# A change to a kernel

A Trainium2 kernel in raw Bass. Each change is traced through the code before it is run; then its result is given, and at the end why.

## The inputs

From the reference program:

~~~python
D_MODEL = 2048
BATCH = 1
SEQ = 256
DEPTH = 1
MEM_LEN = 256
MLA_HEADS = 8
MLA_NOPE_DIM = 128
MLA_ROPE_DIM = 64
MLA_QK_DIM = MLA_NOPE_DIM + MLA_ROPE_DIM
MLA_V_DIM = 128
MLA_Q_RANK = 512
MLA_KV_RANK = 256
SB_HEADS = 8
SB_HEAD_DIM = 128
MLA_OUT = MLA_HEADS * MLA_V_DIM
SB_OUT = SB_HEADS * SB_HEAD_DIM
D_MIX = MLA_OUT + SB_OUT
IN_SPLITS = (MLA_Q_RANK,
             MLA_Q_RANK + MLA_KV_RANK,
             MLA_Q_RANK + MLA_KV_RANK + MLA_ROPE_DIM,
             MLA_Q_RANK + MLA_KV_RANK + MLA_ROPE_DIM + SB_OUT,
             MLA_Q_RANK + MLA_KV_RANK + MLA_ROPE_DIM + 2 * SB_OUT)
IN_COLS = MLA_Q_RANK + MLA_KV_RANK + MLA_ROPE_DIM + 3 * SB_OUT
MEM_HEADS = 4
MEM_HEAD_DIM = 128
N_GROUPS = 4
EXPERTS_PER_GROUP = 8
N_EXPERTS = N_GROUPS * EXPERTS_PER_GROUP
TOP_K = 2
D_EXPERT = 512
Q_BLOCK = 128
ROPE_THETA = 10000.0
EPS = 1e-6
kernel_name = "hymba_mla_stickbreaking_hiermoe_block"
~~~

The reference program's inputs, by name, type and shape:

~~~text
x: float32 [1, 256, 2048]
mem: float32 [1, 256, 2048]
positions: int32 [1, 256]
norm_mix: float32 [1, 2048]
w_in: float32 [1, 2048, 3904]
norm_q_lat: float32 [1, 512]
w_q_b: float32 [1, 512, 1536]
norm_kv_lat: float32 [1, 256]
w_kv_b: float32 [1, 256, 2048]
norm_mla_out: float32 [1, 1024]
norm_sb_out: float32 [1, 1024]
w_out: float32 [1, 2048, 2048]
norm_mem_x: float32 [1, 2048]
norm_mem_src: float32 [1, 2048]
w_mem_q: float32 [1, 2048, 512]
w_mem_kv: float32 [1, 2048, 1024]
w_mem_o: float32 [1, 512, 2048]
norm_ffn: float32 [1, 2048]
w_group: float32 [1, 2048, 4]
b_group: float32 [1, 4]
w_expert_router: float32 [1, 2048, 32]
b_expert: float32 [1, 32]
w_gate: float32 [1, 32, 2048, 512]
w_up: float32 [1, 32, 2048, 512]
w_down: float32 [1, 32, 512, 2048]
norm_final: float32 [2048]
~~~

## The kernel

This version passes the check below. Parts that the changes do not touch are left out, as marked.

~~~python
from contextlib import ExitStack
import concourse.bass as bass
from concourse import mybir
F32 = mybir.dt.float32
F32R = mybir.dt.float32r
I32 = mybir.dt.int32
U32 = mybir.dt.uint32
ALU = mybir.AluOpType
ACT = mybir.ActivationFunctionType
AX = mybir.AxisListType.X
P = 128
SEQ, D = 256, 2048
TT = SEQ // P
KD = D // P
Q_RANK, KV_RANK, ROPE = 512, 256, 64
HEADS, HD = 8, 128
MEM_HEADS = 4
GROUPS, PER_GROUP = 4, 8
EXPERTS = GROUPS * PER_GROUP
FE = 512
# ... lines 21 to 26 stand in the diff
PASS_ROWS = EXPERTS * SLOTS
EPS = 1e-6
# ... lines 29 to 31 left out
RING = 4
BY_GAIN = 3
LAST_BANKS = [[0, 1, 2, 3], [5, 6, 4, 7]]
X_PARTS = 4
OUT_IN_HEAD = {4: (0,), 5: (1,), 6: (2,), 7: (3, 4)}
MIX_TURNS = [(2,), (3, 4), (5,), (6,), (7,), (), (), ()]
UK = 2
UN = 512
Q_LAT, KV_LAT, SB_Q, SB_K, SB_V, Q_PE, Q_NOPE, K_NOPE, V_MLA = 0, 1, 2, 4, 6, 8, 9, 11, 13
MEM_K, MEM_V, W_OUT, MEM_Q, MEM_O, CHUNKS = 15, 16, 17, 25, 26, 30
def chunk_tiles(c):
    if Q_PE <= c < K_NOPE:
        return Q_RANK // P
    if K_NOPE <= c < MEM_K:
        return KV_RANK // P
    if W_OUT <= c < MEM_Q:
        return HEADS
    return MEM_HEADS if c >= MEM_O else KD
def chunk_cols(c):
    return KV_RANK + ROPE if c == KV_LAT else UN
UNITS = []
# ... lines 53 to 57 left out
POS = {unit: n for n, unit in enumerate(UNITS)}
START = [POS[(c, 0)] for c in range(CHUNKS)]
# ... lines 60 to 65 stand in the diff
STANDING = [Q_NOPE, Q_NOPE + 1, K_NOPE, K_NOPE + 1]
BY_VECTOR = list(range(W_OUT, MEM_Q)) + list(range(MEM_O, CHUNKS))
# ... lines 68 to 73 left out
SPLIT_K = dict(SPLITS)
# ... lines 75 to 81 left out
def layer(nc, x, mem, positions, norm_mix, w_in, norm_q_lat, w_q_b, norm_kv_lat, w_kv_b,
# ... lines 83 to 87 left out
    def S(name):
        if name not in sems:
            sems[name] = ctx.enter_context(nc.semaphore(name))
        return sems[name]
    with ctx:
        base = nc.sbuf_base + (-nc.sbuf_base) % 64
        at = [base]
        limit = nc.sbuf_usable_end
        def place(name, shape, dt=F32, offset=None):
            size = 4
            for s in shape[1:]:
                size *= s
            if offset is None:
                offset = at[0]
                at[0] += size + (-size) % 64
            assert offset + size <= limit, (name, offset + size, limit)
            return nc.alloc_sbuf_tensor_at(name, shape, dt, offset=offset)
        x_res = place("x_res", [P, TT, D])
        a_hi_at = at[0]
        a_hi = place("a_hi", [P, KD, SEQ], F32R)
# ... lines 108 to 111 left out
        w_hi = place("w_hi", [P, RING, UK, UN], F32R)
        w_lo = place("w_lo", [P, RING, UK, UN], F32R)
        nat = place("nat", [P, 2, TT, UN])
# ... lines 115 to 125 left out
        before = sb_mask[:, 0:P]
# ... lines 127 to 130 left out
        sums = place("sums", [P, 16])
        rstd = place("rstd", [P, 16])
        rope_cs = place("rope_cs", [P, 2, TT, ROPE // 2])
        small = place("small", [P, 64])
        hot_0 = place("hot_0", [P, TT, SLOTS])
        minus_half = place("minus_half", [P, TT])
# ... lines 137 to 143 stand in the diff
        qsb_t = place("qsb_t", [P, HEADS, SEQ])
        ksb_t = place("ksb_t", [P, HEADS, SEQ])
# ... lines 146 to 159 left out
        mem_junk = place("mem_junk", [P, D], offset=km_at)
        mem_sb = place("mem_sb", [P, TT, D], offset=o_at)
# ... lines 162 to 167 left out
        down = place("down", [P, NJ, D], offset=a_hi_at)
        at[0] = max(at[0], e_at + 5 * 16 * 1024)
# ... lines 170 to 185 left out
        memo_lo = place("memo_lo", [P, MEM_HEADS, SEQ], F32R, offset=w_at + 52 * 1024)
# ... lines 187 to 189 left out
        junk2 = place("junk2", [P, UN], offset=sb_mask_at + 512)
# ... lines 191 to 195 left out
        both = place("both", [P, 36], offset=end_at + 7616)
        xe = place("xe", [P, KD, SLOTS], offset=end_at)
        xe_raw = place("xe_raw", [P, KD, SLOTS], offset=end_at + 2048)
        y_sb = place("y_sb", [P, UN], offset=end_at + 4096)
# ... lines 200 to 202 left out
        comb_t = place("comb_t", [P, TT, P], offset=mla_mask_at)
        act_t = place("act_t", [P, P], offset=mla_mask_at + 1024)
# ... lines 205 to 214 left out
        ps = [ctx.enter_context(nc.psum_tensor(f"ps{i}", [P, 512], F32)) for i in range(8)]
# ... lines 216 to 243 left out
        def chunk_out(c):
            if c in BY_VECTOR:
                return S("chunk_added"), BY_VECTOR.index(c) + 1
            return S("chunk_copied"), sum(1 for d in range(c + 1) if d not in BY_VECTOR)
# ... lines 248 to 278 left out
        SS_MEM, SS_X, SS_Q, SS_KV, SS_A, SS_B, SS_X1, SS_X2, = range(0, 16, 2)
        block = ctx.enter_context(nc.Block())
        @block.sync
        def _(sp):
# ... lines 283 to 420 left out
            for part, (b, q0, q1) in enumerate(((0, 0, 8), (1, 0, 4), (1, 4, 8))):
                sp.wait_ge(S(f"gu_used{b}"), total_2)
                for m, w in enumerate((w_gate, w_up)):
                    rows = w[0, EXPERTS - 1].rearrange("(p k) f -> p (k f)", k=KD)
                    k0 = b * KD // 2
                    sp.dma_start(gu[1][:, m, k0 + q0:k0 + q1, :].rearrange("p k f -> p (k f)"),
                                 rows[:, (k0 + q0) * FE:(k0 + q1) * FE]).then_inc(
                                     S(f"last_loaded{part}"), 16)
            sp.wait_ge(S("down_used"), total_1)
            for half in range(2):
                cols = slice(half * D // 2, (half + 1) * D // 2)
# ... lines 432 to 438 stand in the diff
            for g, (made, need) in ((0, ("final_scaled", 1)), (2, ("final", 1)),
                                    (1, ("final_scaled", 2)), (3, ("final", 2))):
                sp.wait_ge(S(made), need)
                cols = slice(g * UN, (g + 1) * UN)
                sp.dma_start(out[0, 0:P, cols], x_sum[:, 0, cols]).then_inc(S("stored"), 16)
            for half, (scaled, direct) in enumerate(((BY_GAIN, 3), (BY_GAIN, 5))):
                sp.wait_ge(S("final_scaled"), scaled)
                sp.wait_ge(S("final"), direct)
                cols = slice(half * D // 2, (half + 1) * D // 2)
                sp.dma_start(out[0, P:2 * P, cols], x_sum[:, 1, cols]).then_inc(S("stored"), 16)
            sp.wait_ge(S("stored"), 16 * 6)
        @block.tensor
        def _(pe):
            def split_turn(name, src, k_from=0, k_to=None):
                k0, kn = SPLIT0[name], SPLIT_K[name]
# ... lines 454 to 582 left out
            for n, (c, i) in enumerate(LATENT):
                hi, lo = (cq_hi, cq_lo) if c < K_NOPE else (ckv_hi, ckv_lo)
                if c in STANDING:
                    project_standing(c, i, hi, lo)
                else:
# ... lines 588 to 594 stand in the diff
                if h == 0:
                    pe.wait_ge(*chunk_out(V_MLA + 1))
# ... lines 597 to 692 left out
            pe.wait_ge(*chunk_out(MEM_Q - 1))
            split_turn("memx", x_res, KD - 4, KD)
            project_units(MEM_Q, [3], 0, a2_hi, a2_lo)
            def project_tile(c, i, t, hi, lo):
                kn = chunk_tiles(c)
                u = POS[(c, i)]
                acc = ps[acc_bank(c) + t]
                pe.wait_ge(S("w_rounded"), u + 1)
                pe.wait_ge(S("w_split"), u + 1)
                for j in range(UK):
                    k = i * UK + j
                    xh, xl = hi[:, k, t * P:(t + 1) * P], lo[:, k, t * P:(t + 1) * P]
                    wh, wl = w_hi[:, u % RING, j, :], w_lo[:, u % RING, j, :]
                    pe.matmul(acc[:, :], xh, wh, start=(k == 0), stop=False)
                    pe.matmul(acc[:, :], xh, wl, start=False, stop=False)
                    mm = pe.matmul(acc[:, :], xl, wh, start=False, stop=(k == kn - 1))
# ... lines 709 to 714 stand in the diff
                    mm = pe.transpose(ps[5 + t][:, f * P:(f + 1) * P],
                                      nat[:, 1, t, f * P:(f + 1) * P], ident[:, :])
# ... lines 717 to 763 left out
            project_tile(MEM_O, 1, 0, a_hi, memo_lo).then_inc(S("tile_made"), 1)
# ... lines 765 to 769 left out
            project_tile(MEM_O + 1, 1, 0, a_hi, memo_lo).then_inc(S("tile_made"), 1)
            pe.wait_ge(S("memo_lo"), 2)
# ... lines 772 to 774 left out
            def router_turn(q):
                pe.wait_ge(*chunk_out(MEM_O + q))
                for b in range(2):
                    if q >= 1:
                        pe.wait_ge(S("h_copied"), 4 * q - 2 + 2 * b)
                    for i in range(2):
                        for t in range(TT):
                            k = 4 * q + 2 * b + i
                            mm = pe.transpose(ps[4 + b][:, i * SEQ + t * P:i * SEQ + (t + 1) * P],
                                              x_res[:, t, k * P:(k + 1) * P], ident[:, :])
# ... lines 785 to 792 stand in the diff
                mm.then_inc(S("last_turned"), 1)
            def router_logits(q, tiles=range(TT)):
                for t in tiles:
                    for i in range(4):
                        k = 4 * q + i
                        mm = pe.matmul(ps[6 + t][k % 2 * 64:k % 2 * 64 + 64, 0:P], w_r[:, k, :],
                                       h_t[:, q % 2, i, t * P:(t + 1) * P],
                                       start=(k < 2), stop=(k >= KD - 6))
                mm.then_inc(S("logits"), 1)
# ... lines 802 to 806 left out
            project_units(MEM_O + 2, [1], lo=memo_lo)
            pe.wait_ge(S("h_copied"), 4)
# ... lines 809 to 824 stand in the diff
                pe.matmul(ps[2 + t][:, 0:36], parts[:, t * P:(t + 1) * P], both[:, :], start=True, stop=False)
                pe.wait_ge(S("last_copied"), t + 1)
# ... lines 827 to 832 left out
            pe.wait_ge(S("first_chosen"), 1)
# ... lines 834 to 851 stand in the diff
                pe.matmul(ps[2][:, 0:TT * EXPERTS], before, sel, start=True, stop=False)
# ... lines 853 to 857 left out
            def gather(n):
                pe.wait_ge(S("hot_ready"), n + 1)
                pe.wait_ge(S("xe_ready"), n)
# ... lines 861 to 865 left out
                mm.then_inc(S("gathered"), 1)
            def gate_up(b, side, loads, first=False):
                if b == 0:
                    if first:
                        pe.wait_ge(S("gu_loaded0"), FIRST_GU)
                    elif side == 0:
                        pe.wait_ge(S("gu_loaded0"), 32 * loads + FIRST_GU + 32 * len(REFILL) - 64)
                    else:
# ... lines 874 to 880 stand in the diff
                            ps[5][j * SLOTS:(j + 1) * SLOTS, 0:2 * P].rearrange(
# ... lines 882 to 887 left out
            def combine(t, g):
                rows = slice(g * SLOTS, (g + 1) * SLOTS)
                return pe.matmul(ps[g][:, :], comb_t[rows, t, :], y_sb[rows, :], start=True, stop=True)
            def expert(n, side, loads, m=None):
                for b in range(2):
                    if m is not None:
# ... lines 894 to 897 left out
                        for g in range(NJ):
# ... lines 899 to 905 stand in the diff
                    gate_up(b, side, loads, first=m is None)
# ... lines 907 to 933 left out
            def last_expert(n, m):
# ... lines 935 to 937 left out
                def gate_up_part(part, k0, k1):
                    pe.wait_ge(S(f"last_loaded{part}"), 32)
                    for k in range(k0, k1):
                        for j in range(NJ):
                            mm = pe.matmul(
                                ps[5][j * SLOTS:(j + 1) * SLOTS, 0:2 * P].rearrange(
                                    "s (m f) -> s m f", m=2),
# ... lines 945 to 950 stand in the diff
                        for q in range(2):
                            for b in range(2):
                                rows = slice((2 * q + b) * SLOTS, (2 * q + b + 1) * SLOTS)
                                j, n0 = 2 * jj + b, (2 * half + q) * UN
                                mm = pe.matmul(ps[bank][rows, :], act_t[:, j * SLOTS:(j + 1) * SLOTS],
                                               down[:, j, n0:n0 + UN], start=(jj == 0), stop=(jj == 1))
                    mm.then_inc(S("last_down_made"), 1)
                def combine_half(half, t):
                    for q in range(2):
                        rows = slice(2 * q * SLOTS, 2 * (q + 1) * SLOTS)
                        pe.matmul(ps[LAST_BANKS[t][2 * half + q]][:, :], comb_t[rows, t, :],
                                  y_sb[rows, :], start=(half == 0 or t == 1), stop=True).then_inc(
                                      S("last_combined"), 1)
# ... lines 964 to 995 left out
                down_half(0, 7)
                pe.wait_ge(S("last_y"), 1)
# ... lines 998 to 1009 stand in the diff
                                  max_val=MAX_PASSES * EXPERTS // 2 - 1)
# ... lines 1011 to 1015 left out
        def _(sc):
            done = [0]
            def rounded(upto):
                for u in range(done[0], min(upto, len(UNITS))):
# ... lines 1020 to 1024 left out
                    if u >= RING:
                        sc.wait_ge(S("w_used"), u - RING + 1)
# ... lines 1027 to 1029 left out
            def square(src, acc, junk):
                sc.activation(junk, src, ACT.Square, accum_out=acc).then_inc(S("squared"), 1)
            sq = [0]
# ... lines 1033 to 1067 left out
            def x_squares(q, chunk_junk, tiles=range(TT)):
                for t in tiles:
                    if xsq[0]:
                        sc.wait_ge(S("x_squared"), xsq[0])
                    sc.activation(chunk_junk[:, :], x_res[:, t, q * UN:(q + 1) * UN], ACT.Square,
                                  accum_out=chunk_ss[:, t, q:q + 1]).then_inc(S("x_squared"), 1)
                    xsq[0] += 1
# ... lines 1075 to 1104 left out
            for c in range(Q_LAT, Q_PE):
# ... lines 1106 to 1111 left out
                elif c == KV_LAT:
                    chunk_copy(c, lambda t: c_kv[:, t, :], SS_X)
                    sc.wait_ge(*chunk_out(c))
                    squares_of(c_kv[:, :, 0:KV_RANK], SS_KV, junk[:, 0:KV_RANK])
                    sc.dma_start(mem_sb[:, :, :], mem[0].rearrange("(t p) d -> p t d", p=P)).then_inc(
# ... lines 1117 to 1124 left out
                else:
                    n0 = (c - SB_V) * UN
                    chunk_copy(c, lambda t: v_sb[:, t, n0:n0 + UN], SS_X)
                if c == SB_K:
# ... lines 1129 to 1134 stand in the diff
                    split_head("mem", 16, START[Q_PE], k_from=2 * n, k_to=2 * n + 2)
                if POS[(c, i)] + 1 < DONE[c]:
# ... lines 1137 to 1139 left out
                elif c in STANDING:
                    sc.wait_ge(S("w_used"), DONE[c])
                    for b in range(2):
                        ins = sc.activation(standing_dst(c)[:, 2 * b:2 * b + 2, :].rearrange("p h t -> p (h t)"),
                                            ps[acc_bank(c) + b][:, :], ACT.Copy)
                    ins.then_inc(S("chunk_copied"), 1)
# ... lines 1146 to 1154 stand in the diff
                    sc.wait_ge(S("heads_summed"), h - 1)
                sc.activation((head_sq if h else head_sum)[:, :, :], o_t[:, h:KD:HEADS, :],
                              ACT.Square).then_inc(S("head_squared"), 1)
            for i in range(HEADS + 1):
# ... lines 1159 to 1177 left out
                if i >= 1:
# ... lines 1179 to 1181 left out
                    sc.activation(pt_mla[:, :], ps[4][:, 0:BLK], ACT.Copy).then_inc(
                        S("probs_copied"), 1)
                if i < HEADS:
                    sc.wait_ge(S("mla_max"), h + 1)
                    for t, cols in enumerate((slice(0, P), slice(P, BLK))):
                        ins = sc.activation(p_mla[:, h % 2, cols], p_mla[:, h % 2, cols], ACT.Exp,
                                            bias=row_n[:, h, t:t + 1],
# ... lines 1189 to 1194 stand in the diff
                for n in OUT_IN_HEAD.get(i, ()):
                    out_head(n)
# ... lines 1197 to 1257 left out
            for q in range(1, 4):
                rounded(DONE[MEM_O + q - 1] + RING)
                sc.wait_ge(*chunk_out(MEM_O + q - 1))
                x_squares(q - 1, junk2)
            sc.wait_ge(S("h_turned"), 6)
            sc.wait_ge(S("logits"), 1)
            for i in (2, 3):
                sc.activation(h_t[:, 0, i, :], ps[5][:, i % 2 * SEQ:(i % 2 + 1) * SEQ], ACT.Copy,
# ... lines 1266 to 1277 stand in the diff
            sc.activation(rt[:, 674:676], rt[:, 672:674], ACT.Exp).then_inc(S("second_exp"), 1)
            def expert(n, m=None):
# ... lines 1280 to 1286 left out
                sc.activation(comb_t[:, :, :], ps[6][:, 0:TT * P].rearrange(
                    "p (t a) -> p t a", t=TT), ACT.Copy).then_inc(S("bank6_copied"), 1)
                sc.wait_ge(S("down_used"), n + 1)
                sc.activation(y_sb[:, :], ps[7][:, :], ACT.Copy).then_inc(S("y_copied"), 1)
# ... lines 1291 to 1300 left out
            sc.dma_start(g_row[:, :], norm_final[0:D // 2].rearrange("(a d) -> a d", a=1)).then_inc(
                S("final_row_loaded"), 16)
            for g in range(2):
                sc.wait_ge(S("final_gain_spread"), g + 1)
                sc.activation(g_fin[:, g * UN:(g + 1) * UN], ps[4][:, :], ACT.Copy).then_inc(
# ... lines 1306 to 1308 left out
            sc.activation(comb_t[:, :, :], ps[6][:, 0:TT * P].rearrange("p (t a) -> p t a", t=TT),
                          ACT.Copy).then_inc(S("last_comb_copied"), 1)
# ... lines 1311 to 1313 left out
            def last_y(half, bank):
# ... lines 1315 to 1321 stand in the diff
                sc.activation(squares[:, :], src, ACT.Square, accum_out=chunk_ss[:, t, g:g + 1]
                              ).then_inc(S("final_squared"), 1)
            last_y(0, 7)
            for i, (t, g) in enumerate(((0, 0), (0, 1), (1, 0))):
                sc.wait_ge(S("last_added"), i + 1)
                last_square(i, t, g, x_sum[:, t, g * UN:(g + 1) * UN])
            last_y(1, 0)
            for g in (2, 3):
                sc.wait_ge(S("last_combined"), 3 + g)
                last_square(1 + g, 0, g, ps[LAST_BANKS[0][g]][:, :])
            sc.wait_ge(S("last_added"), 5)
            last_square(5, 1, 2, x_sum[:, 1, 2 * UN:3 * UN])
            for i, (t, g) in enumerate(((0, 0), (0, 1), (1, 0))):
# ... lines 1335 to 1339 left out
        def _(ve):
# ... lines 1341 to 1354 left out
            def split_rest(name, g0, a0=0, hi=a_hi, lo=a_lo, k_from=0, k_to=None):
                k0, kn = SPLIT0[name], SPLIT_K[name]
# ... lines 1357 to 1364 left out
            def out_rest(n):
                p = OUT_PAIRS[n]
                ve.wait_ge(S("out_hi"), 2 * n + 2)
                for i in range(2):
                    k = 2 * p + i
                    ve.scalar_tensor_tensor(
                        out=a_lo[:, k, :], in0=o_t[:, k, :], scalar=g_t[:, 54 + k:55 + k],
                        in1=a_hi[:, k, :], op0=ALU.mult, op1=ALU.subtract).then_inc(S("out_lo"), 1)
            def copy_turned(c):
                dst = None if c == KV_LAT else turned_dst(c)
                for b in range(1 if c == KV_LAT else 2):
                    m = bank0[c] + b
                    ve.wait_ge(S("turned"), m + 1)
                    if c == KV_LAT:
                        ve.wait_ge(S("kpe_cleared"), 1)
                        for side in range(2):
                            rows = slice(side * ROPE, (side + 1) * ROPE)
                            ins = ve.tensor_copy(kpe_t[rows, side, :], ps[turn_bank(m)][rows, 0:SEQ])
                        ins.then_inc(S("turn_copied"), 1)
# ... lines 1384 to 1393 stand in the diff
                    a = rt_a[:, 0, 0:n].rearrange("p (h c) -> p h c", h=heads)
                    b = rt_a[:, 1, 0:n].rearrange("p (h c) -> p h c", h=heads)
                    d = rt_a[:, 2, 0:n].rearrange("p (h c) -> p h c", h=heads)
                    e = rt_a[:, 3, 0:n].rearrange("p (h c) -> p h c", h=heads)
                    ve.tensor_tensor(a, x1(t), cb, ALU.mult)
                    ve.tensor_tensor(b, x2(t), sb, ALU.mult)
                    ve.tensor_tensor(d, x2(t), cb, ALU.mult)
                    link(ve.tensor_tensor(e, x1(t), sb, ALU.mult))
                    ve.tensor_tensor(dst1(t), a, b, ALU.subtract)
                    link(ve.tensor_tensor(dst2(t), d, e, ALU.add))
# ... lines 1404 to 1446 left out
            for c in range(Q_LAT, Q_PE):
# ... lines 1448 to 1450 left out
                if SB_Q <= c - 1 < SB_V:
# ... lines 1452 to 1454 left out
                    if c - 1 == SB_K + 1:
# ... lines 1456 to 1458 left out
                        ve.wait_ge(*chunk_out(KV_LAT))
# ... lines 1460 to 1463 left out
                        ve.tensor_copy(kn[:, :, ROPE:2 * ROPE], kn[:, :, 0:ROPE]).then_inc(
                            S("roped"), 1)
            copy_turned(KV_LAT)
            for n, (c, i) in enumerate(LATENT):
# ... lines 1468 to 1481 stand in the diff
                ve.tensor_copy(o_t[:, h:KD:HEADS, :],
                               ps[6][:, :].rearrange("p (m t) -> p m t", m=2)).then_inc(S("o_copied"), 1)
            ve.wait_ge(S("w_used"), START[MEM_K])
            for i in range(HEADS + 1):
                if i >= 1:
                    h = i - 1
                    ve.wait_ge(S("sb_later"), h + 1)
                    ve.tensor_tensor(sb_b[:, h % 2], ps[5][:, 0:BLK], sb_b[:, h % 2],
                                     ALU.add).then_inc(S("sb_summed"), 1)
# ... lines 1491 to 1538 left out
            def add_chunk(c, n0):
                ve.wait_ge(S("w_used"), DONE[c])
                for t in range(TT):
                    xs = x_res[:, t, n0:n0 + UN]
                    ins = ve.tensor_tensor(xs, ps[acc_bank(c) + t][:, :], xs, ALU.add)
                ins.then_inc(S("chunk_added"), 1)
            def add_heads(c):
                q, g = divmod(c - W_OUT, 2)
                col = (SS_A, SS_B)[g]
                ve.wait_ge(S("w_used"), DONE[c])
                for t in range(TT):
                    xs = x_res[:, t, q * UN:(q + 1) * UN]
# ... lines 1551 to 1557 left out
                if g == 0:
                    ve.wait_ge(S("half_added"), 2 * q + 2)
                    ve.sem_inc(S("chunk_added"), 1)
# ... lines 1561 to 1566 stand in the diff
            def memx_rests(q):
                split_rest("memx", 32, hi=a2_hi, lo=a2_lo, k_from=4 * q, k_to=4 * q + 4)
# ... lines 1569 to 1586 left out
            def mem_max(t, p):
                ve.wait_ge(S("mem_scored"), 2 * t + p + 1)
                heads = slice(2 * p, 2 * p + 2)
# ... lines 1590 to 1636 left out
            def add_tile(c, t):
                xs = x_res[:, t, (c - MEM_O) * UN:(c - MEM_O + 1) * UN]
                return ve.tensor_tensor(xs, ps[acc_bank(c) + t][:, :], xs, ALU.add)
            for q in range(2):
                ve.wait_ge(S("tile_made"), q + 1)
                add_tile(MEM_O + q, 0)
            for q in range(2):
                if q == 0:
                    split_w(DONE[MEM_O] + RING - 1)
                ve.wait_ge(S("w_used"), DONE[MEM_O + q])
                add_tile(MEM_O + q, 1).then_inc(S("chunk_added"), 1)
# ... lines 1648 to 1653 left out
            def last_copy(t):
                ve.wait_ge(S("last_turned"), t + 1)
                ve.wait_ge(S("logits"), 2)
                ve.tensor_tensor(h_t[:, 1, :, t * P:(t + 1) * P],
                                 ps[4 + t][:, :].rearrange("p (i t) -> p i t", i=4),
                                 g_t[:, 82:86].rearrange("p (i a) -> p i a", a=1).to_broadcast([P, 4, P]),
                                 ALU.mult).then_inc(S("last_copied"), 1)
            ve.tensor_tensor(both[:, :], ident[:, 0:36], ident[:, 64:100], ALU.add).then_inc(
                S("both_made"), 1)
# ... lines 1663 to 1672 stand in the diff
                for d in dims:
                    n *= d
# ... lines 1675 to 1736 left out
            def turn_slots(bank, k0, k1):
                kn = k1 - k0
                link(ve.transpose(xe_raw[:, k0:k1, :],
                                  ps[bank][:, 0:kn * SLOTS].rearrange("p (q k) -> p k q", k=kn)))
# ... lines 1741 to 1750 stand in the diff
            for i in range(2):
                ins = ve.tensor_tensor(picks[:, i],
                                       bc(iota32[:, :].rearrange("p (a e) -> p a e", a=1), TT, EXPERTS),
                                       bc(ei[:, :, i:i + 1], TT, EXPERTS), ALU.is_equal)
            link(ins)
# ... lines 1756 to 1761 stand in the diff
                link(ve.tensor_reduce(gsum, gexp, AX, ALU.add))
                link(ve.tensor_scalar(den, r2, 1.0, None, ALU.add))
# ... lines 1764 to 1880 left out
            def last_add(count, t, g):
                ve.wait_ge(S("last_combined"), count)
                xs = x_sum[:, t, g * UN:(g + 1) * UN]
                ve.tensor_tensor(xs, ps[LAST_BANKS[t][g]][:, :], xs, ALU.add).then_inc(
                    S("last_added"), 1)
            for i in range(4):
                last_add(i + 1, i // 2, i % 2)
            def last_square(count, g):
                if count:
                    ve.wait_ge(S("vector_squared"), count)
                xs = x_sum[:, 1, g * UN:(g + 1) * UN]
                ve.scalar_tensor_tensor(out=squares_v[:, :], in0=xs, scalar=1.0, in1=xs, op0=ALU.mult,
                                        op1=ALU.mult, accum_out=chunk_ss[:, 1, g:g + 1]).then_inc(
                                            S("vector_squared"), 1)
# ... lines 1895 to 1901 stand in the diff
            last_add(7, 1, 2)
            last_sum(0, 5, 1)
            last_add(8, 1, 3)
            ve.wait_ge(S("last_added"), 6)
            last_square(1, 3)
            last_sum(1, 6, 2)
            ve.wait_ge(S("final_gain_loaded"), 16)
            for t, g in ((0, 2), (0, 3), (1, 1), (1, 2), (1, 3)):
                ve.wait_ge(S("final_rstd"), t + 1)
                cols = slice(g * UN, (g + 1) * UN)
                src = x_sum[:, t, cols] if t else ps[LAST_BANKS[t][g]][:, :]
                ve.scalar_tensor_tensor(out=x_sum[:, t, cols], in0=src, scalar=rstd[:, t:t + 1],
                                        in1=g_fin[:, cols], op0=ALU.mult, op1=ALU.mult).then_inc(
                                            S("final"), 1)
        @block.gpsimd
        def _(gp):
# ... lines 1918 to 1925 left out
            half = ROPE // 2
# ... lines 1927 to 1941 left out
            link(gp.iota(iota32[:, :], [[1, SLOTS]], base=0, channel_multiplier=0,
                         allow_small_or_imprecise_dtypes=True))
# ... lines 1944 to 1949 stand in the diff
                    r = rstd[:, col:col + TT]
                    link(gp.tensor_scalar(r, sums[:, col:col + TT], 1.0 / width, EPS, ALU.mult, ALU.add))
                    ins = gp.tensor_tensor(r, r, minus_half[:, :], ALU.pow)
                ins.then_inc(S("rstd"), 1)
# ... lines 1954 to 1960 left out
            norms([SS_Q], Q_RANK, "squared", 2 * TT)
# ... lines 1962 to 1968 stand in the diff
                gp.wait_ge(S("head_squared"), h + 1)
                if h >= 2:
                    gp.wait_ge(S("heads_summed"), h - 1)
                gp.tensor_tensor(head_sum[:, :, :], head_sum[:, :, :], head_sq[:, :, :],
                                 ALU.add).then_inc(S("heads_summed"), 1)
            for i in range(HEADS + 1):
# ... lines 1975 to 1979 left out
                if i < HEADS:
# ... lines 1981 to 1986 stand in the diff
            add_squares(HEADS - 1)
# ... lines 1988 to 2041 left out
~~~

## The check

Each version is built for the chip and then run in the instruction-level simulator with its race detector on. The run must end, and the outputs must be finite and agree with the reference within bounds. A version can fail by a data race, a semaphore race, a deadlock, NaN or inf, wrong values, a read of memory that it has not written, or a refusal by the build. The simulator fills memory that was never written with NaN and refuses most reads of bytes that still belong to an earlier tile.

## Change 1, to the kernel above

~~~diff
--- before.py
+++ after.py
@@ -21,6 +21,8 @@
 SLOTS = 32
 NJ = P // SLOTS
 MAX_PASSES = SEQ // SLOTS
+HALF_BANK = (1, 3)
+FIRST_PARTS = [(4, 0, 4), (7, 4, 8), (6, 8, 16)]
 REFILL = [(0, 2), (2, 4), (4, 8), (8, 16)]
 FIRST_GU, SECOND_GU = 16 * 11, 16 * 14
 AHEAD = 3
@@ -60,6 +62,7 @@
 DONE = [POS[(c, chunk_tiles(c) // UK - 1)] + 1 for c in range(CHUNKS)]
 EARLY_AT = [START[W_OUT + 2] + 4 + 2 * n for n in range(12)] + [START[MEM_Q] + 5 + n for n in range(4)]
 LATENT = [(c, i) for c in range(Q_PE, MEM_K) for i in range(chunk_tiles(c) // UK)]
+ROPE_AT = [(Q_NOPE, 0), (Q_NOPE + 1, 0)]
 MEM_UNITS = [(c, i) for c in (MEM_K, MEM_V) for i in range(KD // UK)]
 OUT_PAIRS = [0, 1, 4, 2, 5, 6, 3, 7]
 TURNED = [SB_Q, SB_Q + 1, SB_K, SB_K + 1, KV_LAT, Q_PE, MEM_K, MEM_Q]
@@ -137,7 +140,7 @@
         iota32 = place("iota32", [P, SLOTS])
         gate_w = place("gate_w", [P, 2, TT])
         rel = place("rel", [P, 2, TT])
-        chunk_ss = place("chunk_ss", [P, TT, 4])
+        chunk_ss = place("chunk_ss", [P, TT, 5])
         n_iter = place("n_iter", [P, 4], I32)
         pos_i = place("pos_i", [P, TT], I32)
         e_at = at[0]
@@ -432,7 +435,7 @@
                 wd = w_down[0, EXPERTS - 1].rearrange("(p j) d -> p j d", j=NJ)
                 for j in range(NJ):
                     sp.dma_start(down[:, j, cols], wd[:, j, cols]).then_inc(
-                        S(f"last_down{half}{j // 2}"), 16)
+                        S(f"last_down{half}{j // 2 if half == 0 else j // 3}"), 16)
             sp.wait_ge(S("gu_used1"), total_1)
             sp.dma_start(g_fin[:, D // 2:D], norm_final[D // 2:D].rearrange("(a d) -> a d", a=1).to_broadcast(
                 [P, D // 2])).then_inc(S("final_gain_loaded"), 16)
@@ -588,7 +591,7 @@
                     project_units(c, [i], 0, hi, lo)
                 if n < KD // 2:
                     split_turn("mem", mem_sb, 2 * n, 2 * n + 2)
-                if (c, i) == (Q_NOPE + 1, 0):
+                if (c, i) == (K_NOPE + 1, 0):
                     turn(Q_PE)
             def scores(h):
                 s, z = ps[0], ps[1]
@@ -709,6 +712,21 @@
                 if t == TT - 1:
                     mm.then_inc(S("w_used"), 1)
                 return mm
+            def project_halves(c, i, t, hi, lo):
+                u = POS[(c, i)]
+                for half in range(2):
+                    cols = slice(half * UN // 2, (half + 1) * UN // 2)
+                    acc = ps[HALF_BANK[half]][:, 0:UN // 2]
+                    for j in range(UK):
+                        k = i * UK + j
+                        xh, xl = hi[:, k, t * P:(t + 1) * P], lo[:, k, t * P:(t + 1) * P]
+                        wh, wl = w_hi[:, u % RING, j, cols], w_lo[:, u % RING, j, cols]
+                        pe.matmul(acc, xh, wh, start=(k == 0), stop=False)
+                        pe.matmul(acc, xh, wl, start=False, stop=False)
+                        mm = pe.matmul(acc, xl, wh, start=False, stop=(k == chunk_tiles(c) - 1))
+                    if half == 0 and i == chunk_tiles(c) // UK - 1:
+                        mm.then_inc(S("tile_made"), 1)
+                mm.then_inc(S("w_used"), 1)
             def turn_queries(t):
                 pe.wait_ge(S(f"queries_copied{t}"), 1)
                 for f in range(MEM_HEADS):
@@ -785,8 +803,10 @@
                     mm.then_inc(S("h_turned"), 1)
             def last_turn(t):
                 pe.wait_ge(S("h_copied"), 12)
-                pe.wait_ge(*((S("tile_added"), 1) if t == 0 else chunk_out(CHUNKS - 1)))
+                pe.wait_ge(*((S("tile_added"), 1) if t == 0 else (S("last_half_added"), 1)))
                 for i in range(4):
+                    if t == 1 and i == 2:
+                        pe.wait_ge(*chunk_out(CHUNKS - 1))
                     k = KD - 4 + i
                     mm = pe.transpose(ps[4 + t][:, i * P:(i + 1) * P], x_res[:, t, k * P:(k + 1) * P],
                                       ident[:, :])
@@ -809,16 +829,17 @@
             router_logits(0)
             pe.wait_ge(*chunk_out(bank_user(MEM_O + 3)))
             project_tile(MEM_O + 3, 0, 0, a_hi, memo_lo)
-            project_tile(MEM_O + 3, 0, 1, a_hi, memo_lo)
             router_turn(2)
+            project_halves(MEM_O + 3, 0, 1, a_hi, memo_lo)
             pe.wait_ge(S("h_copied"), 8)
             router_logits(1)
             project_tile(MEM_O + 3, 1, 0, a_hi, memo_lo).then_inc(S("tile_made"), 1)
-            project_tile(MEM_O + 3, 1, 1, a_hi, memo_lo)
+            project_halves(MEM_O + 3, 1, 1, a_hi, memo_lo)
             last_turn(0)
             pe.wait_ge(S("h_copied"), 12)
-            router_logits(2)
+            router_logits(2, (0,))
             last_turn(1)
+            router_logits(2, (1,))
             pe.wait_ge(S("both_made"), 1)
             for t in range(TT):
                 pe.wait_ge(S("logits_copied"), t + 1)
@@ -834,18 +855,17 @@
             pe.matmul(ps[2][:, 0:TT], before, chosen_0, start=True, stop=False)
             pe.matmul(ps[2][:, 1:TT], ones[:, :], chosen_0[:, 0:1], start=False, stop=True).then_inc(
                 S("first_ranked"), 1)
-            def gather_first():
-                pe.wait_ge(S("last_copied"), TT)
-                for half in range(2):
-                    for t in range(TT):
-                        pe.wait_ge(S("hot_0_ready"), t + 1)
-                        for g in range(NJ):
-                            rows = x_res[:, t, g * UN:(g + 1) * UN].rearrange("p (q k) -> p q k", k=KD)
-                            mm = pe.matmul(ps[4 + 2 * half][g * SLOTS:(g + 1) * SLOTS, 0:2 * P].rearrange(
-                                               "s (q k) -> s q k", k=KD // 2),
-                                           hot_0[:, t, :], rows[:, :, half * KD // 2:(half + 1) * KD // 2],
-                                           start=(t == 0), stop=(t == TT - 1))
-                    mm.then_inc(S("half_gathered" if half == 0 else "gathered"), 1)
+            def gather_first(n):
+                bank, k0, k1 = FIRST_PARTS[n]
+                for t in range(TT):
+                    pe.wait_ge(S("hot_0_ready"), t + 1)
+                    for g in range(NJ):
+                        rows = x_res[:, t, g * UN:(g + 1) * UN].rearrange("p (q k) -> p q k", k=KD)
+                        mm = pe.matmul(ps[bank][g * SLOTS:(g + 1) * SLOTS, 0:SLOTS * (k1 - k0)].rearrange(
+                                           "s (q k) -> s q k", k=k1 - k0),
+                                       hot_0[:, t, :], rows[:, :, k0:k1],
+                                       start=(t == 0), stop=(t == TT - 1))
+                mm.then_inc(S("gathered" if k1 == KD else "part_gathered"), 1)
             def rank_all():
                 pe.wait_ge(S("chosen"), 1)
                 sel = rt[:, 528:528 + TT * EXPERTS]
@@ -874,7 +894,9 @@
                         pe.wait_ge(S("gu_loaded1"), 32 * loads + SECOND_GU - 32)
                 for kk in range(KD // 2):
                     k = b * (KD // 2) + kk
-                    if first and k == REFILL[1][1]:
+                    if first and k == FIRST_PARTS[1][1]:
+                        gather_first(2)
+                        pe.wait_ge(S("part_ready"), 2)
                         rank_all()
                     for j in range(NJ):
                         mm = pe.matmul(
@@ -899,7 +921,7 @@
                             mm = combine(b, g)
                         mm.then_inc(S("combined"), 1)
                     if m is None:
-                        pe.wait_ge(*((S("half_ready"), 1) if b == 0 else (S("xe_ready"), 1)))
+                        pe.wait_ge(*((S("part_ready"), 1) if b == 0 else (S("xe_ready"), 1)))
                     elif b == 0:
                         pe.wait_ge(S("xe_ready"), n + 1)
                         pe.wait_ge(S("act_ready"), n)
@@ -945,6 +967,26 @@
                                 xe[:, k, :], gu[1][:, :, k, j * P:(j + 1) * P],
                                 start=(k == 0), stop=(k == KD - 1))
                     return mm
+                def down_second(bank):
+                    for j in range(NJ):
+                        if j == 0:
+                            pe.wait_ge(S("last_down10"), 48)
+                        if j == 3:
+                            pe.wait_ge(S("last_down11"), 16)
+                        for r in range(4):
+                            n0 = 2 * UN + r * UN // 2
+                            mm = pe.matmul(ps[bank][r * SLOTS:(r + 1) * SLOTS, 0:UN // 2],
+                                           act_t[:, j * SLOTS:(j + 1) * SLOTS],
+                                           down[:, j, n0:n0 + UN // 2], start=(j == 0), stop=(j == 3))
+                    mm.then_inc(S("last_down_made"), 1)
+                def combine_second(t):
+                    for r in range(4):
+                        rows, c0 = slice(r * SLOTS, (r + 1) * SLOTS), r % 2 * UN // 2
+                        mm = pe.matmul(ps[LAST_BANKS[t][2 + r // 2]][:, c0:c0 + UN // 2],
+                                       comb_t[rows, t, :], y_sb[rows, 0:UN // 2],
+                                       start=(t == 1), stop=(t == 1 or r % 2 == 1))
+                        if r % 2 == 1:
+                            mm.then_inc(S("last_combined"), 1)
                 def down_half(half, bank):
                     for jj in range(2):
                         pe.wait_ge(S(f"last_down{half}{jj}"), 32)
@@ -998,12 +1040,14 @@
                 combine_half(0, 0)
                 combine_half(0, 1)
                 pe.wait_ge(S("last_added"), 1)
-                down_half(1, 0)
+                down_second(0)
                 pe.wait_ge(S("last_y"), 2)
-                combine_half(1, 0)
+                combine_second(0)
                 pe.wait_ge(S("final_gain_copied"), 2)
-                combine_half(1, 1)
-            gather_first()
+                combine_second(1)
+            pe.wait_ge(S("last_copied"), TT)
+            gather_first(0)
+            gather_first(1)
             expert(0, 0, 1)
             pe.wait_ge(S("routed"), 1)
             pairs = pe.value_load(n_iter[0:1, 2:3], min_val=EXPERTS // 2 - 1,
@@ -1129,6 +1173,10 @@
                     split_head("q", 48, hi=cq_hi)
                 if c == SB_K + 1:
                     split_head("kv", 52, hi=ckv_hi)
+            def mem_squares(t):
+                square(mem_sb[:, t], sums[:, SS_MEM + t:SS_MEM + t + 1], mem_junk[:, :])
+                sq[0] += 1
+                sc.wait_ge(S("squared"), sq[0])
             for n, (c, i) in enumerate(LATENT):
                 rounded(POS[(c, i)] + RING)
                 if n < KD // 2:
@@ -1146,9 +1194,8 @@
                 else:
                     t = c - V_MLA
                     chunk_copy(c, lambda s: v_mla[:, s, t * UN:(t + 1) * UN])
-                    square(mem_sb[:, t], sums[:, SS_MEM + t:SS_MEM + t + 1], mem_junk[:, :])
-                    sq[0] += 1
-                    sc.wait_ge(S("squared"), sq[0])
+                    if t == 0:
+                        mem_squares(t)
             def head_square(h):
                 sc.wait_ge(S("o_copied"), h + 1)
                 if h >= 2:
@@ -1189,6 +1236,8 @@
                                             accum_out=row_s[:, h, t:t + 1])
                     ins.then_inc(S("mla_probs"), 1)
                     rounded(START[MEM_K] + 2 * i + RING)
+                if i == 0:
+                    mem_squares(1)
                 if i == 3:
                     sc.wait_ge(S("rstd"), 4)
                     to_nat(MEM_K, SS_MEM)
@@ -1266,12 +1315,17 @@
                               scale=g_t[:, 78 + i:79 + i]).then_inc(S("h_copied"), 1)
             sc.wait_ge(S("tile_added"), 1)
             x_squares(3, junk2, (0,))
+            for half, ready in enumerate(((S("last_half_added"), 1), chunk_out(CHUNKS - 1))):
+                sc.wait_ge(*ready)
+                sc.wait_ge(S("x_squared"), xsq[0])
+                sc.activation(junk2[:, 0:UN // 2],
+                              x_res[:, 1, 3 * UN + half * UN // 2:3 * UN + (half + 1) * UN // 2],
+                              ACT.Square, accum_out=chunk_ss[:, 1, 3 + half:4 + half]).then_inc(S("x_squared"), 1)
+                xsq[0] += 1
             for t in range(TT):
-                sc.wait_ge(S("logits"), 3)
+                sc.wait_ge(S("logits"), 3 + t)
                 sc.activation(parts[:, t * P:(t + 1) * P], ps[6 + t][:, 0:P], ACT.Copy).then_inc(
                     S("logits_copied"), 1)
-            sc.wait_ge(*chunk_out(CHUNKS - 1))
-            x_squares(3, junk2, (1,))
             sc.wait_ge(S("logits_ready"), 1)
             sc.activation(rt[:, 664:672], rt[:, 656:664], ACT.Exp).then_inc(S("group_exp"), 1)
             sc.wait_ge(S("second_gap"), 1)
@@ -1315,7 +1369,8 @@
                 sc.wait_ge(S("last_down_made"), half + 1)
                 if half:
                     sc.wait_ge(S("last_combined"), 2 * TT)
-                sc.activation(y_sb[:, :], ps[bank][:, :], ACT.Copy).then_inc(S("last_y"), 1)
+                n = UN if half == 0 else UN // 2
+                sc.activation(y_sb[:, 0:n], ps[bank][:, 0:n], ACT.Copy).then_inc(S("last_y"), 1)
             def last_square(count, t, g, src):
                 if count:
                     sc.wait_ge(S("final_squared"), count)
@@ -1384,10 +1439,10 @@
                     else:
                         ve.tensor_copy(dst[:, 2 * b:2 * b + 2, :].rearrange("p h t -> p (h t)"),
                                        ps[turn_bank(m)][:, :]).then_inc(S("turn_copied"), 1)
-            def rope(dst1, dst2, x1, x2, heads):
+            def rope(dst1, dst2, x1, x2, heads, tiles=range(TT)):
                 c = rope_cs[:, 0]
                 s = rope_cs[:, 1]
-                for t in range(TT):
+                for t in tiles:
                     cb = c[:, t:t + 1, :].to_broadcast([P, heads, ROPE // 2])
                     sb = s[:, t:t + 1, :].to_broadcast([P, heads, ROPE // 2])
                     n = heads * ROPE // 2
@@ -1468,14 +1523,16 @@
                 split_w(POS[(c, i)] + RING)
                 if n < KD // 2:
                     split_rest("mem", 16, k_from=2 * n, k_to=2 * n + 2)
-                if (c, i) == (Q_PE, 1):
-                    j = TURNED.index(Q_PE)
-                    ve.wait_ge(*chunk_out(Q_PE))
-                    qn = nat[:, j % 2].rearrange("p t (h c) -> p t h c", c=ROPE)
+                if (c, i) in ROPE_AT:
+                    t = ROPE_AT.index((c, i))
+                    if t == 0:
+                        ve.wait_ge(*chunk_out(Q_PE))
+                    qn = nat[:, TURNED.index(Q_PE) % 2].rearrange("p t (h c) -> p t h c", c=ROPE)
                     rope(lambda t: qn[:, t, :, 0:half], lambda t: qn[:, t, :, half:ROPE],
-                         lambda t: qn[:, t, :, 0:half], lambda t: qn[:, t, :, half:ROPE], HEADS)
-                    ve.tensor_copy(small[:, 62:63], small[:, 33:34]).then_inc(S("roped"), 1)
-                if (c, i) == (Q_NOPE + 1, 0):
+                         lambda t: qn[:, t, :, 0:half], lambda t: qn[:, t, :, half:ROPE], HEADS, (t,))
+                    if t == TT - 1:
+                        ve.tensor_copy(small[:, 62:63], small[:, 33:34]).then_inc(S("roped"), 1)
+                if (c, i) == (K_NOPE + 1, 0):
                     copy_turned(Q_PE)
             def o_copy(h):
                 ve.wait_ge(S("o_made"), h + 1)
@@ -1561,6 +1618,7 @@
                 else:
                     ins.then_inc(S("chunk_added"), 1)
             def x_sums(col, squares_):
+                ve.wait_ge(S("chunk_ss_cleared"), 1)
                 ve.wait_ge(S("x_squared"), squares_)
                 ve.tensor_reduce(sums[:, col:col + TT].rearrange("p (t a) -> p t a", a=1),
                                  chunk_ss[:, :, :], AX, ALU.add).then_inc(S("sums_made"), 1)
@@ -1663,10 +1721,15 @@
             router_copy(2)
             ve.wait_ge(S("tile_made"), 3)
             add_tile(MEM_O + 3, 0).then_inc(S("tile_added"), 1)
+            def add_half(half):
+                xs = x_res[:, 1, 3 * UN + half * UN // 2:3 * UN + (half + 1) * UN // 2]
+                return ve.tensor_tensor(xs, ps[HALF_BANK[half]][:, 0:UN // 2], xs, ALU.add)
+            ve.wait_ge(S("tile_made"), 4)
+            add_half(0).then_inc(S("last_half_added"), 1)
             ve.wait_ge(S("w_used"), DONE[MEM_O + 3])
-            add_tile(MEM_O + 3, 1).then_inc(S("chunk_added"), 1)
+            add_half(1).then_inc(S("chunk_added"), 1)
             last_copy(0)
-            x_sums(SS_X2, 8 * TT)
+            x_sums(SS_X2, 8 * TT + 1)
             last_copy(1)
             def field(a, *dims):
                 n = 1
@@ -1741,10 +1804,9 @@
                 gb = g_ffn[:, k0:k1].rearrange("p (k a) -> p k a", a=1)
                 return ve.tensor_tensor(xe[:, k0:k1, :], xe_raw[:, k0:k1, :], bc(gb, kn, SLOTS), ALU.mult)
             ve.wait_ge(S("ffn_gain_loaded"), 16)
-            ve.wait_ge(S("half_gathered"), 1)
-            turn_slots(4, 0, KD // 2).then_inc(S("half_ready"), 1)
-            ve.wait_ge(S("gathered"), 1)
-            turn_slots(6, KD // 2, KD).then_inc(S("xe_ready"), 1)
+            for n, (bank, k0, k1) in enumerate(FIRST_PARTS[0:2]):
+                ve.wait_ge(S("part_gathered"), n + 1)
+                turn_slots(bank, k0, k1).then_inc(S("part_ready"), 1)
             for t in range(TT):
                 ins = ve.max_index(ei[:, t, :], em8[:, t, :], in_group[:, t, :])
             link(ins)
@@ -1756,6 +1818,9 @@
             ve.tensor_tensor(sel, picks[:, 0], picks[:, 1], ALU.add).then_inc(S("chosen"), 1)
             ve.tensor_tensor(gap.rearrange("p (t a) -> p t a", a=1), em8[:, :, 1:2], em8[:, :, 0:1],
                              ALU.subtract).then_inc(S("second_gap"), 1)
+            ve.wait_ge(S("gathered"), 1)
+            bank, k0, k1 = FIRST_PARTS[2]
+            turn_slots(bank, k0, k1).then_inc(S("xe_ready"), 1)
             def gates():
                 ve.wait_ge(S("group_exp"), 1)
                 ve.wait_ge(S("second_exp"), 1)
@@ -1895,7 +1960,7 @@
             def last_sum(t, by_scalar, by_vector):
                 ve.wait_ge(S("final_squared"), by_scalar)
                 ve.wait_ge(S("vector_squared"), by_vector)
-                ve.tensor_reduce(sums[:, t:t + 1], chunk_ss[:, t, :], AX, ALU.add).then_inc(
+                ve.tensor_reduce(sums[:, t:t + 1], chunk_ss[:, t, 0:4], AX, ALU.add).then_inc(
                     S("final_summed"), 1)
             ve.wait_ge(S("last_added"), 4)
             last_square(0, 1)
@@ -1944,6 +2009,7 @@
             gp.sem_inc(S("consts"), 1)
             gp.memset(kpe_t[:, :, :], 0.0).then_inc(S("kpe_cleared"), 1)
             gp.memset(minus_half[:, :], -0.5)
+            gp.memset(chunk_ss[:, :, 4:5], 0.0).then_inc(S("chunk_ss_cleared"), 1)
             def norms(cols, width, made, count):
                 gp.wait_ge(S(made), count)
                 for col in cols:
@@ -1962,7 +2028,6 @@
             scale_latent(c_q, Q_RANK, SS_Q, 2)
             norms([SS_KV], KV_RANK, "squared", 3 * TT)
             scale_latent(c_kv, KV_RANK, SS_KV, 3)
-            norms([SS_MEM], D, "squared", 4 * TT)
             def diagonals(v):
                 return v.rearrange("p (b c) -> p b c", c=P)[:, 0:3:2, :]
             def add_squares(h):
@@ -1981,6 +2046,8 @@
                     gp.wait_ge(S("sb_logs"), i + 1)
                     gp.tensor_tensor(diagonals(sb_m[:, :]), diagonals(sb_m[:, :]),
                                      diagonals(sb_mask[:, :]), ALU.mult).then_inc(S("sb_masked"), 1)
+                if i == 1:
+                    norms([SS_MEM], D, "squared", 4 * TT)
                 if 3 <= i < HEADS:
                     add_squares(i - 2)
             add_squares(HEADS - 2)
~~~

### Trace

1. Hunks in order.
- Constants `HALF_BANK = (1, 3)`, `FIRST_PARTS` (banks 4, 7, 6), `ROPE_AT`.
- `chunk_ss` grows to five columns.
- Sync: half 1 of `down` splits 3+1 over `last_down10`/`last_down11`.
- PE: `turn(Q_PE)` moves to `(K_NOPE + 1, 0)`.
- PE: `project_halves` (banks 1, 3; `tile_made`, `w_used`).
- PE: `last_turn` waits on `last_half_added`, then `chunk_added`.
- PE: router order; `router_logits(2)` split per tile.
- PE: `gather_first(n)`, `part_gathered`, `part_ready`; part 2 inside `gate_up`.
- PE: `down_second`, `combine_second` (banks 0, 2, 3, 4, 7) and their calls.
- Scalar: `mem_squares(1)` moves to head trip 0.
- Scalar: two half squares, `logits` wait `3 + t`, narrower `last_y`.
- Vector: `rope` per tile; `copy_turned(Q_PE)` moves.
- Vector: `chunk_ss_cleared` wait, `add_half`, count 17, three `turn_slots`, `last_sum` on `0:4`.
- GpSimd: memset of column 4; `norms([SS_MEM])` moves to `i == 1`.

2. Rope. `LATENT` runs (8,0), (8,1), (9,0), (9,1), (10,0), (10,1), (11,0), (12,0), (13,0), (14,0). Tile 0 is roped at n = 2 behind `chunk_out(Q_PE)`, tile 1 at n = 4, and `roped` rises once, at `t == TT - 1`. `turn(Q_PE)` and `copy_turned(Q_PE)` both sit at n = 7, after the last "mem" split on each engine. The body of `turn` and its bank bookkeeping are left out.

3. `mem_squares(1)` reads `mem_sb[:, 1]`, placed at `o_at`. Can `o_copy(0)` overwrite it first? The helper ends with `sc.wait_ge(S("squared"), sq[0])`, and the first `probs_copied` increment comes at trip 1, after that wait. `o_copy(0)` waits on `o_made`; the PE lines tying `o_made` to `probs_copied`, and the placement of `o_t`, are left out. GpSimd needs `squared` 8 at `i == 1`, supplied at scalar trip 0; scalar needs `rstd` 4 only at `i == 3`, so the chain runs forward.

4. `project_halves` carries no `w_rounded`/`w_split` wait. Each call follows `project_tile(MEM_O + 3, i, 0, ...)`, which waits for the same `u + 1`. Are banks 1 and 3 free? `acc_bank` is left out; the printed guards are `chunk_out(bank_user(MEM_O + 3))` and `router_turn(2)`, now placed first, with `chunk_out(MEM_O + 2)`. Every earlier chunk has therefore been added. Each half owns a bank, k runs 0..3, `start` falls at k = 0, output is 256 columns. `w_used` rises once per unit, since tile 0 adds nothing. `tile_made` is 1, 2, 3 from the printed `project_tile` lines and 4 from half 0 at i = 1, matching `ve.wait_ge(S("tile_made"), 4)`.

5. `last_turn(1)`: k = 12, 13 read columns 1536:1792, written by `add_half(0)` behind `last_half_added`; k = 14, 15 read 1792:2048 behind `chunk_out(CHUNKS - 1)`. `logits` goes 1, 2, 3 (tile 0), 4 (tile 1), and scalar copies `ps[6]` at 3 and `ps[7]` at 4. The later write of `ps[3]` at `ps[2 + t]` follows the wait that covers `add_half(1)`.

6. `x_squared`: the old total was 16, with chunk 3 of tile 1 one square; it is now two, giving 17 = `8 * TT + 1`. Column 4 is zeroed by the GpSimd memset in SBUF, and `x_sums` waits on `chunk_ss_cleared` before its first five-column read. Scalar writes `chunk_ss[:, 1, 4]` only behind `chunk_added` from vector, later than that wait. Tile 0 keeps zero there, and `last_sum` leaves the column out. Each half square waits on `x_squared` before reusing `junk2`.

7. Gather. Part 0 writes `ps[4][g*32:(g+1)*32, 0:128]`, part 1 `ps[7]` 0:128, part 2 `ps[6]` 0:256; `turn_slots` reads the same widths with `k=kn`. Bank 4 is behind `last_copied` 2, banks 6 and 7 behind `logits_copied` 2. PE: `part_ready` 1, k = 0..3, `gather_first(2)`, `part_ready` 2, `chosen`. Vector: parts 0 and 1, `chosen`, then `gathered` 1, then `xe_ready` 1, which b = 1 needs for k = 8..15. `gathered` is raised before PE waits on `chosen`, so no cycle forms. The four g matmuls are column tiles on separate quadrants.

8. `down_second`. For half 1, j // 3 gives 0, 0, 0, 1: totals 48 and 16, each waited in full. Bank 0 is free behind `last_added` 1. Quadrant r takes columns 1024 + 256r, with K = 128 and `start` at j = 0 per quadrant. `last_y(1, 0)` copies the 256 written columns. `last_combined` still reaches 5, 6 for t = 0 and 7, 8 for t = 1.

9. `combine_second`, values. For t = 1, r = 0 starts bank 4 at columns 0:256 and r = 1 starts it again at 256:512; the second start clears bits only, and nothing accumulates afterwards. For t = 0, `start` is False, as in the old `combine_half(1, 0)`; the lines that seed banks 2 and 3 are left out.

10. `combine_second`, banks. `rows = slice(r * SLOTS, (r + 1) * SLOTS)` puts the operands at partitions 0, 32, 64, 96 with K = 32: four different row tiles. `comb_t[rows, t, :]` has 128 columns, so each output covers all four quadrants. The destination is `ps[LAST_BANKS[t][2 + r // 2]]`. For t = 0: r = 0 and r = 1 both write bank 2, r = 2 and r = 3 both write bank 3. For t = 1: bank 4 twice, then bank 7 twice. Does anything separate r = 0 from r = 1? The loop body holds no wait, and the increment sits only on odd r. The Trainium skill, "TensorE: Matmul & The Clock Gate", says matmuls in distinct row groups run concurrently, starting a few nanoseconds apart; program order of start and end does not keep them from overlapping. The Trainium skill, "PSUM — Partial Sum Buffer", says different row tiles may not access one bank at the same time, that software must synchronise them, and that such writes into one bank and quadrant raised the collision error at four or more columns; here there are 256. The replaced code avoided this: `combine_half` gives each q its own bank, and `combine` writes `ps[g]` per row tile. The pair r = 0, r = 1 on bank 2 is an unordered bank conflict on every schedule.

11. Weighing. Steps 4 to 9 close on printed waits and counts; steps 2 and 3 rest partly on lines left out and show no fault in what is printed. The one fault that follows from printed lines is step 10, certain whenever `combine_second(0)` executes, first on bank 2. The operands themselves are legal for TensorE, so a refusal by the build ranks below it, and a pass needs the conflict to go unreported. The forecast is a failure by PSUM bank conflict, a data race.

Verdict before the run: it fails with a data race (chance of passing: 22 in 100).

### Result

The version failed with a data race.

~~~text
PsumBankConflict: PSUM bank conflict (core 0): PE WRITE(ps2) and the earlier PE WRITE(ps2) both use PSUM bank 2, partitions 0-31, and nothing orders them: the earlier instruction is PE instruction #5323 and engine PE is only synchronized with PE instructions through #5322. PSUM collision: two Tensor Engine matmuls from different row tiles (stationary operands at SBUF partitions 0 and 32, tiling mode 32x128) write the same PSUM bank quadrant (partitions 0-127 and 0-127) without ordering. The PE array runs different row tiles of one tiling mode concurrently; on trn2 this is NRT error 1004 (PSUM_COLLISION) at 4 or more fp32 columns per matmul and silently wrong sums at 1-2 columns.
Prior Instruction I-3898 :  PE Matmult wait:S[last_y]>=2 out=[dt.float32@ps2_set:[[512, 128], [1, 256]]] in=[dt.float32@y_sb_127_set:[[512, 32], [1, 256]], dt.float32@comb_t_131_set:[[256, 32], [1, 128]]] start_tensor_calc=False stop_tensor_calc=False tile_size=(32, 128) tile_position=(0, 0) 
Current Instruction I-3899 :  PE Matmult out=[dt.float32@ps2_set+256:[[512, 128], [1, 256]]] in=[dt.float32@y_sb_127_set+16384:[[512, 32], [1, 256]], dt.float32@comb_t_131_set+8192:[[256, 32], [1, 128]]] start_tensor_calc=False stop_tensor_calc=True tile_size=(32, 128) tile_position=(32, 0)  update:S[last_combined]++1
~~~

## Trying a fix

Step 10 found it: I-3898 and I-3899 are r = 0 and r = 1 of `combine_second(0)`, row tiles 0 and 32, both on `ps2`. Each bank's even-r matmul must complete before its odd-r one; waits on the existing `last_down_made` do this for both tiles, without another semaphore.

~~~diff
--- before.py
+++ after.py
@@ -981,11 +981,12 @@
                     mm.then_inc(S("last_down_made"), 1)
                 def combine_second(t):
-                    for r in range(4):
+                    for r in (0, 2, 1, 3):
+                        if r == 1:
+                            pe.wait_ge(S("last_down_made"), 2 * t + 4)
                         rows, c0 = slice(r * SLOTS, (r + 1) * SLOTS), r % 2 * UN // 2
                         mm = pe.matmul(ps[LAST_BANKS[t][2 + r // 2]][:, c0:c0 + UN // 2],
                                        comb_t[rows, t, :], y_sb[rows, 0:UN // 2],
                                        start=(t == 1), stop=(t == 1 or r % 2 == 1))
-                        if r % 2 == 1:
-                            mm.then_inc(S("last_combined"), 1)
+                        mm.then_inc(S("last_combined" if r % 2 == 1 else "last_down_made"), 1)
                 def down_half(half, bank):
                     for jj in range(2):
~~~

`last_down_made` stands at 2 after `down_second(0)`. r = 0 and r = 2, on different banks, raise it to 4, then 6 for t = 1, before r = 1 and r = 3 return. Scalar's waits for 1 and 2 precede `last_y` 2, so they cannot race with these increments. `last_combined` keeps its order 5 to 8. The risk is a left-out use of the count or a later fault that the abort hid; a pass is more likely. Chance of passing: 87 in 100.

The patched version passed the check.

The run confirms that each bank's even-r and odd-r matmuls are now ordered and that the reused count disturbs no waiter; the patched version was not run on a chip. The patch cures the fault and keeps the half-width combine. Waiting for both even-r matmuls gives up a possible overlap of r = 1 with r = 2, which use different banks. No other printed place shows the slip.

## Why change 1 failed

The deciding rule is from the Trainium skill, "PSUM — Partial Sum Buffer": software must order writes from different row tiles into one bank and quadrant. The failing version would fail on a chip too, with error 1004 at 256 columns. Before the change `combine_half` gave each q its own bank, and `combine` each g, so these row tiles needed no wait between them.

The trace in hindsight. The forecast was right, and step 10 decided it; its bank list and its reading of the missing wait hold. Step 11 overstates when it says that steps 4 to 9 close on printed waits and counts: steps 4 and 9 themselves name left-out lines.

Steps 2, 3, 4, 6 and 9 rested on left-out lines: the body of `turn`, the link from `probs_copied` to `o_made`, `acc_bank`, an `x_sums` call earlier than the one printed call, which stands after `add_half(1)`, and the seeding of banks 2 and 3. The patched version keeps those edits and `start=(t == 1)`, and it passed, which settles these doubts for the simulator's check only. The failing run stopped at bank 2 and never reached the conflicts on banks 3, 4 and 7 that step 10 lists; the patched version orders those too.

To carry over. When a change makes matmuls that use fewer than 128 rows of the array share a PSUM bank, list operand start partition against destination bank and quadrants for each matmul. Two different row tiles of one tiling mode on one bank and quadrant need a wait or an explicit drain between them, where a wait must follow the earlier matmul's completion, directly or through another wait; disjoint columns do not replace it.
